# A change to a kernel

A Trainium2 kernel in Tile. Each change is traced through the code before it is run; then its result is given, and at the end why.

## The inputs

From the reference program:

~~~python
D_MODEL = 2048
BATCH = 1
SEQ = 256
DEPTH = 1
N_MEM = 256
ATT_HEAD_DIM = 128
ATT_WIDTH = D_MODEL // 2
ATT_HEADS = ATT_WIDTH // ATT_HEAD_DIM
MOBA_BLOCK = 256
MOBA_TOPK = 3
Q_CHUNK = 64
SGU_WIDTH = D_MODEL // 2
SGU_CHUNK = 128
SGU_GROUP_DIM = 128
SGU_GROUPS = SGU_WIDTH // SGU_GROUP_DIM
MEM_HEADS = 4
MEM_WIDTH = D_MODEL // 2
MEM_HEAD_DIM = MEM_WIDTH // MEM_HEADS
N_BRANCH = 3
DN_ALPHA = (2 * DEPTH) ** 0.25
DN_BETA = (8 * DEPTH) ** -0.25
LN_EPS = 1e-5
IN_WIDTHS = (ATT_WIDTH, ATT_WIDTH, ATT_WIDTH, ATT_WIDTH,
             SGU_WIDTH, SGU_WIDTH, SGU_WIDTH,
             MEM_WIDTH, MEM_WIDTH,
             N_BRANCH * D_MODEL)
kernel_name = 'moba_gmlp_memxattn_gated_hybrid'
_first_inputs = setup_inputs
_narrow_inputs = setup_inputs
~~~

The reference program's inputs, by name, type and shape:

~~~text
x: float32 [1, 256, 2048]
mem: float32 [1, 256, 2048]
w_in: float32 [2048, 15360]
w_mem_k: float32 [2048, 1024]
w_mem_v: float32 [2048, 1024]
w_s: float32 [8, 128, 128]
b_s: float32 [8, 128]
ln_v_g: float32 [1024]
ln_v_b: float32 [1024]
w_branch_attn: float32 [1024, 2048]
w_branch_sgu: float32 [1024, 2048]
w_branch_mem: float32 [1024, 2048]
w_out: float32 [2048, 2048]
ln_g: float32 [2048]
ln_b: float32 [2048]
~~~

## The kernel

This version passes the check below.

~~~python
from contextlib import ExitStack
import concourse.bass as bass
import concourse.tile as tile
from concourse import mybir
from concourse.masks import make_identity
from concourse._compat import with_exitstack
F32 = mybir.dt.float32
F32R = mybir.dt.float32r
AF = mybir.ActivationFunctionType
ALU = mybir.AluOpType
AX = mybir.AxisListType
P = 128
D = 2048
S = 256
W = 1024
KT = D // P
NH = 8
MH = 4
ALPHA = 2.0 ** 0.25
EPS = 1e-5
MASKED = -3.0e38
@with_exitstack
def decoder_layer(ctx, tc, xT, memT, x_tok, w_st, w_mv, w_mk, w_zc, w_qc, w_za, w_qk, w_ug, w_zg,
                  w_br, w_o, w_sT, sgu_bc, ln_g, ln_b, out):
    nc = tc.nc
    const = ctx.enter_context(tc.tile_pool(name="const", bufs=1))
    big = ctx.enter_context(tc.tile_pool(name="big", bufs=1))
    wts = ctx.enter_context(tc.tile_pool(name="wts", bufs=1))
    work = ctx.enter_context(tc.tile_pool(name="work", bufs=2))
    dram = ctx.enter_context(tc.tile_pool(name="dram", bufs=1, space=bass.MemoryType.DRAM))
    psum = ctx.enter_context(tc.tile_pool(name="psum", bufs=1, space=bass.MemoryType.PSUM))
    def w1(name, shape=(P, S)):
        return work.tile(list(shape), F32, tag="w1", name=name, bufs=8)
    def w2(name, shape=(P, 512)):
        return work.tile(list(shape), F32, tag="w2", name=name, bufs=6)
    def snap(name, shape=(P, 512)):
        return work.tile(list(shape), F32, tag="snap", name=name, bufs=5)
    def spill(name, shape, dt=F32):
        return dram.tile(list(shape), dt, tag=name, name=name)
    def new_acc(name):
        return psum.tile([P, 512], F32, tag="acc", name=name, bufs=3)
    def new_sps(name):
        return psum.tile([P, 512], F32, tag="sps", name=name, bufs=3)
    def new_aux(name, shape):
        return psum.tile(list(shape), F32, tag="aux", name=name, bufs=2)
    def split(hi, lo, v):
        nc.scalar.activation(hi, v, AF.Copy)
        nc.vector.tensor_tensor(lo, v, hi.bitcast(F32), op=ALU.subtract)
    late, pending = [], []
    def step(run):
        old = late[:]
        del late[:]
        run()
        for fn in old:
            fn()
    def tick():
        for item in list(pending):
            item.pop(0)()
            if not item:
                pending.remove(item)
    def flush():
        while late:
            step(lambda: None)
        while pending:
            tick()
    chunks, held_at = [], {}
    raw, ready, act_raw = {}, [], {}
    ptr = {"load": 0, "half": 0}
    hold = {}
    loaded = {}
    riders = {}
    def load_chunk(i):
        if 0 < i < 20:
            with tc.issue_after(loaded[i - 1].ins):
                load_one(i)
        else:
            load_one(i)
        for fn in riders.pop(i, ()):
            with tc.issue_after(loaded[i].ins):
                fn()
    def load_one(i):
        if i % 3 == 2 and i < 16 or i >= OUT and (i - OUT) % 3 == 2:
            t = big.tile([P, 2, 1024], F32, tag="vg", name=f"raw{i}")
        else:
            t = wts.tile([P, 2, 1024], F32, tag="raw", name=f"raw{i}", bufs=2)
        raw[i] = t
        if i < 8:
            a = w2(f"mraw{i}", (P, 2, S))
            act_raw[i] = a
            if i == 0:
                for kk in range(2):
                    nc.sync.dma_start(a[:, kk], memT[:, kk])
                    for c in (slice(0, 512), slice(512, 1024)):
                        loaded[i] = nc.sync.dma_start(t[:, kk, c], chunks[i][:, kk, c])
                return
            nc.sync.dma_start(a, memT[:, 2 * i:2 * i + 2, :])
        for h in range(2) if i < 4 else (slice(0, 2),):
            loaded[i] = nc.sync.dma_start(t[:, h], chunks[i][:, h])
    def room_after(i):
        return i - 3 if i <= 16 or i >= OUT + 2 else i - 2
    def load_after(c):
        while ptr["load"] < len(chunks) and room_after(ptr["load"]) <= c:
            ptr["load"] += 1
            load_chunk(ptr["load"] - 1)
    def prep_half():
        i, h = divmod(ptr["half"], 2)
        ptr["half"] += 1
        if i in held_at:
            hi, lo = held_at[i](h)
            split(hi, lo, raw[i][:, h].rearrange("p (k c) -> p k c", c=S))
        else:
            hi = wts.tile([P, 1024], F32R, tag="hi", name=f"hi{i}_{h}", bufs=3)
            lo = wts.tile([P, 1024], F32R, tag="lo", name=f"lo{i}_{h}", bufs=3)
            n = 512 if i == 0 else 1024
            for c in range(0, 1024, n):
                split(hi[:, c:c + n], lo[:, c:c + n], raw[i][:, h, c:c + n])
            ready.append((hi, lo))
        if h == 1:
            del raw[i]
            load_after(i)
    def c_half(ahead=2):
        while len(ready) < ahead + 1 and ptr["half"] < 2 * len(chunks):
            prep_half()
        return ready.pop(0)
    for w in (w_mv, w_mk, w_zc, w_qc):
        chunks += [w[j] for j in range(8)]
    chunks += [w_za[j] for j in range(3)]
    chunks += [w_br[2 * 8 + j] for j in range(8)]
    chunks += [w_za[j] for j in range(3, 8)]
    chunks += [w_qk[j] for j in range(16)]
    chunks += [w_ug[j] for j in range(3)]
    chunks += [w_br[j] for j in range(8)]
    chunks += [w_ug[j] for j in range(3, 8)]
    chunks += [w_zg[j] for j in range(8)]
    chunks += [w_br[8 + j] for j in range(8)]
    def held(i, kh):
        def dst(h):
            k0 = 8 * kh + 4 * h
            if not hold:
                hold[0] = big.tile([P, KT, 2 * S], F32R, tag="hl", name="hold")
                hold[1] = [wts.tile([P, 4, 2 * S], F32R, tag=("rA", "rB")[q % 2], name=f"hold{q}",
                                    bufs=(2, 4)[q % 2]) for q in range(4)]
            t = hold[0][:, k0:k0 + 4] if i == 0 else hold[1][k0 // 4]
            return t[:, :, 0:S], t[:, :, S:2 * S]
        return dst
    OUT = len(chunks)
    for j in range(16):
        chunks.append(w_o[j])
        if j in (4, 7, 10, 13):
            held_at[len(chunks) - 1] = held(*divmod((4, 7, 10, 13).index(j), 2))
    chunks = [c.rearrange("p (h f) -> p h f", h=2) for c in chunks]
    def channels_mm(ps, x, hi, lo, first, last):
        nc.tensor.matmul(ps, hi, x, start=first, stop=False)
        return nc.tensor.matmul(ps[:, S:2 * S], lo, x[:, 0:S], start=False, stop=last)
    def channel_tile(xs, name, fin):
        ps = new_acc(name)
        for h in range(2):
            hi, lo = c_half()
            for k in range(8):
                c = slice(k * P, (k + 1) * P)
                channels_mm(ps, xs(8 * h + k), hi[:, c], lo[:, c], h == 0 and k == 0, h == 1 and k == 7)
            if h == 1:
                def done():
                    fin(ps)
                    tick()
                late.append(done)
            yield
    def joined(out_ap, ps, name):
        lo = w1(f"{name}l")
        nc.scalar.activation(lo, ps[:, S:2 * S], AF.Copy)
        nc.vector.tensor_tensor(out_ap, ps[:, 0:S], lo, op=ALU.add)
    def rstd_of(mv, n, name):
        v = work.tile([P, n], F32, tag="rs_v", name=f"{name}v")
        r = work.tile([P, n], F32, tag="rs_r", name=f"{name}r")
        t = work.tile([P, n], F32, tag="rs_t", name=f"{name}t")
        nc.vector.tensor_scalar(v, mv[:, :, 1], EPS, None, op0=ALU.add)
        nc.scalar.activation(r, v, AF.Sqrt)
        nc.vector.reciprocal(r, r)
        nc.vector.tensor_tensor(t, r, r, op=ALU.mult)
        nc.vector.tensor_tensor(t, t, v, op=ALU.mult)
        nc.vector.tensor_scalar(t, t, -0.5, 1.5, op0=ALU.mult, op1=ALU.add)
        nc.vector.tensor_tensor(r, r, t, op=ALU.mult)
        return r
    zero = const.tile([P, P], F32, name="zero")
    nc.vector.memset(zero, 0.0)
    warm = new_aux("warm", (P, P))
    for i in range(8):
        nc.tensor.matmul(warm, zero, zero, start=True, stop=True)
    ident = const.tile([P, P], F32, name="ident")
    make_identity(nc, ident)
    mask = const.tile([P, 384], F32, name="mask")
    nc.gpsimd.memset(mask, 0.0)
    for c0 in (0, 256):
        nc.gpsimd.affine_select(out=mask[:, c0:c0 + P], in_=mask[:, c0:c0 + P], compare_op=ALU.is_ge,
                                fill=MASKED, base=0, pattern=[[-1, P]], channel_multiplier=1)
    xhl = big.tile([P, KT, 2 * S], F32R, tag="hl", name="xhl")
    xT_v = xT.rearrange("p (f g k) s -> g p f k s", f=2, g=2)
    xhl_v = xhl.rearrange("p (f g k) s -> g p f k s", f=2, g=2)
    xf_d = {(f, g): spill(f"xf{f}_{g}", (P, 4, 2 * P)) for f in (1, 2, 3, 4) for g in range(2)}
    def x_stages():
        X, F = {}, {}
        def load(g):
            def go():
                X[g] = wts.tile([P, 2, 4, S], F32, tag="rB", name=f"X{g}", bufs=4)
                nc.sync.dma_start(X[g], xT_v[g])
            return go
        def parts(g, f):
            return lambda: split(xhl_v[g][:, f, :, 0:S], xhl_v[g][:, f, :, S:2 * S], X[g][:, f])
        def sums(g):
            def go():
                F[g] = [snap(f"F{g}{i}", (P, 4, P)) for i in range(4)]
                a11, a12 = (X[g][:, f, :, 0:P] for f in range(2))
                a21, a22 = (X[g][:, f, :, P:S] for f in range(2))
                s1, s2, s3, s4 = F[g]
                nc.vector.tensor_tensor(s1, a21, a22, op=ALU.add)
                nc.vector.tensor_tensor(s2, s1, a11, op=ALU.subtract)
                nc.vector.tensor_tensor(s3, a11, a21, op=ALU.subtract)
                nc.vector.tensor_tensor(s4, a12, s2, op=ALU.subtract)
            return go
        def sum_parts(g, i):
            def go():
                t = wts.tile([P, 4, 2 * P], F32R, tag="xsf", name=f"xw{g}{i}", bufs=3)
                split(t[:, :, 0:P], t[:, :, P:2 * P], F[g][i])
                late.append(lambda: nc.sync.dma_start(xf_d[i + 1, g], t.bitcast(F32)))
            return go
        return ([load(0), load(1)], [fn for g in range(2) for fn in
                                     [parts(g, 0), parts(g, 1), sums(g)] + [sum_parts(g, i) for i in range(4)]])
    x_loads, x_work = x_stages()
    UNITS = 8
    PRODUCTS = ("M1", "M5", "M6", "M3", "M7", "M4", "M2")
    FORM = {"M5": 1, "M6": 2, "M3": 4, "M7": 3}
    rt, shl, xsf, sp = {}, {}, {}, {}
    def s_load(u, blk, h):
        if u >= UNITS:
            return
        tag, bufs = ("rA", 2) if blk == 0 else ("rB", 4)
        t = wts.tile([P, 2048], F32, tag=tag, name=f"b{blk}_{u}_{h}", bufs=bufs)
        nc.sync.dma_start(t, w_st[u, blk, h])
        rt[u, blk, h] = t
    B11, B12, B22, B21 = range(4)
    def s_sum(s):
        u, r = divmod(s, 14)
        if u >= UNITS:
            return
        p, h = divmod(r, 2)
        other = {"M5": B12, "M6": B22, "M4": B21}.get(PRODUCTS[p])
        if other is not None:
            o = rt[u, B11, h]
            nc.vector.tensor_tensor(o, rt[u, other, h], o, op=ALU.subtract)
    def s_prep(s):
        u, r = divmod(s, 14)
        if u >= UNITS:
            return
        p, h = divmod(r, 2)
        p = PRODUCTS[p]
        if p in FORM:
            t = wts.tile([P, 4, 2 * P], F32R, tag="xsf", name=f"xf{s}", bufs=3)
            nc.sync.dma_start(t.bitcast(F32), xf_d[FORM[p], h])
            xsf[s] = t
        b = lambda blk: rt[u, blk, h]
        sub = lambda o, x, y: nc.vector.tensor_tensor(o, x, y, op=ALU.subtract)
        src = {"M1": B11, "M5": B11, "M6": B11, "M4": B11, "M3": B22, "M7": B12, "M2": B21}[p]
        hi = wts.tile([P, 2048], F32R, tag="shl", name=f"sh{s}", bufs=4)
        lo = wts.tile([P, 2048], F32R, tag="shl", name=f"sl{s}", bufs=4)
        split(hi, lo, b(src))
        shl[s] = (hi, lo)
        if p == "M3":
            sub(b(B12), b(B22), b(B12))
            s_load(u, B21, h)
        elif p == "M7":
            s_load(u + 1, B12, h)
        elif p == "M4":
            s_load(u + 1, B11, h)
        elif p == "M2":
            s_load(u + 1, B22, h)
    def s_stream(finish):
        bank, kept = {}, {}
        def keep(name, ps):
            kept[name] = snap(name)
            nc.scalar.activation(kept[name], ps, AF.Copy)
        def result(u, t, n, ps, name):
            r = kept[name]
            nc.vector.tensor_tensor(r, ps, r, op=ALU.add)
            finish(u, t, n, r)
        def evacuate(u, p):
            if p == "M1":
                keep(f"k1_{u}", bank["b"])
            elif p == "M5":
                keep(f"k5_{u}", bank["d"])
            elif p == "M6":
                keep(f"k6_{u}", bank["b"])
            elif p == "M3":
                result(u, 0, 1, bank["d"], f"k6_{u}")
            elif p == "M7":
                keep(f"k7_{u}", bank["b"])
                result(u, 1, 1, bank["b"], f"k5_{u}")
            elif p == "M4":
                result(u, 1, 0, bank["c"], f"k7_{u}")
            else:
                result(u, 0, 0, bank["a"], f"k1_{u}")
        BANK = {"M1": "b", "M6": "b", "M7": "b", "M5": "d", "M3": "d", "M4": "c", "M2": "a"}
        for s in range(14 * UNITS):
            u, r = divmod(s, 14)
            p, h = divmod(r, 2)
            p = PRODUCTS[p]
            if h == 0 and p in ("M1", "M5", "M4", "M2"):
                bank[BANK[p]] = new_sps(f"s{p}_{u}")
            ps = bank[BANK[p]]
            hi, lo = shl.pop(s)
            for kk in range(4):
                k = 4 * h + kk
                if p in FORM:
                    ah, al = xsf[s][:, kk, 0:P], xsf[s][:, kk, P:2 * P]
                else:
                    k += 0 if p == "M1" else 8
                    t = P if p == "M4" else 0
                    ah, al = xhl[:, k, t:t + P], xhl[:, k, S + t:S + t + P]
                c = slice(kk * 512, (kk + 1) * 512)
                first = h == 0 and kk == 0 and p in ("M1", "M5", "M4", "M2")
                last = h == 1 and kk == 3
                nc.tensor.matmul(ps, ah, hi[:, c], start=first, stop=False, skip_group_check=True)
                nc.tensor.matmul(ps, ah, lo[:, c], start=False, stop=False, skip_group_check=True)
                nc.tensor.matmul(ps, al, hi[:, c], start=False, stop=last, skip_group_check=True)
            xsf.pop(s, None)
            s_sum(s + 3)
            s_prep(s + 2)
            if h == 1:
                late.append(lambda u=u, p=p: evacuate(u, p))
            yield
    memhl = [wts.tile([P, 4, 2 * S], F32R, tag="shl", name=f"memhl{q}", bufs=4) for q in range(4)]
    mem_k = lambda k: memhl[k // 4][:, k % 4, :]
    x_k = lambda k: xhl[:, k, :]
    mv_d = {(t, n): spill(f"mv{t}{n}", (P, 512)) for t in range(2) for n in range(2)}
    mk_d = [spill(f"mk{j}", (P, S)) for j in range(8)]
    def store(dst, src):
        late.append(lambda: nc.sync.dma_start(dst, src))
    def mem_values():
        ps = [[new_acc(f"mv{t}{n}") if t + n < 2 else new_sps(f"mv{t}{n}") for n in range(2)] for t in range(2)]
        for kp in range(8):
            if kp == 0:
                load_after(-1)
            a = act_raw.pop(kp)
            n = 1 if kp == 0 else 2
            for c in range(0, 2, n):
                k = 2 * kp + c
                d = memhl[k // 4][:, k % 4:k % 4 + n]
                split(d[:, :, 0:S], d[:, :, S:2 * S], a[:, c:c + n])
            for kk in range(2):
                k = 2 * kp + kk
                hi, lo = c_half(1 if k == 0 else 2)
                xh, xl = ([mem_k(k)[:, o + t * P:o + (t + 1) * P] for t in range(2)] for o in (0, S))
                for t in range(2):
                    for lhs, rhs in ((xh[t], hi), (xh[t], lo), (xl[t], hi)):
                        for n in range(2):
                            nc.tensor.matmul(ps[t][n], lhs, rhs[:, n * 512:(n + 1) * 512],
                                             start=(k == 0 and rhs is hi and lhs is xh[t]),
                                             stop=(k == KT - 1 and lhs is xl[t]))
                yield
        def evacuate():
            for t in range(2):
                for n in range(2):
                    v = w2(f"mvs{t}{n}")
                    if n:
                        nc.scalar.activation(v, ps[t][n], AF.Copy)
                    else:
                        nc.vector.tensor_copy(v, ps[t][n])
                    store(mv_d[t, n], v)
        late.append(evacuate)
    def mem_keys():
        for j in range(8):
            def fin(ps, j=j):
                v = w1(f"mk{j}")
                joined(v, ps, f"mk{j}")
                store(mk_d[j], v)
            yield from channel_tile(mem_k, f"mk{j}", fin)
    def run(gen):
        left = [True]
        def go():
            left[0] = next(gen, "end") != "end"
        while left[0]:
            step(go)
            yield
    first = lambda blk, h: lambda: s_load(0, blk, h)
    riders.update({4: [x_loads[0]], 6: [x_loads[1]], 9: [first(B12, 0)], 11: [first(B12, 1)],
                   13: [first(B11, 0)], 14: [first(B11, 1)], 16: [first(B22, 0)], 17: [first(B22, 1)]})
    for _ in run(mem_values()):
        pass
    for i, _ in enumerate(run(mem_keys())):
        if x_work:
            x_work.pop(0)()
    while x_work:
        x_work.pop(0)()
        step(lambda: None)
    s_prep(0)
    s_prep(1)
    s_sum(2)
    yhl = {}
    def new_y(b):
        yhl[b] = big.tile([P, NH, 2 * S], F32R, tag="y", name=f"yhl{b}")
    def put_y(b, j, y):
        split(yhl[b][:, j, 0:S], yhl[b][:, j, S:2 * S], y)
    def gate_tiles(w, func, d, tiles=range(8)):
        for j in tiles:
            def fin(ps, j=j):
                v = w1(f"{w}{j}")
                joined(v, ps, f"{w}{j}")
                nc.scalar.activation(v, v, func)
                store(d[j], v)
            yield from channel_tile(x_k, f"{w}{j}", fin)
    szc_d, sza_d, gu_d = ([spill(f"{n}{j}", (P, S)) for j in range(8)] for n in ("szc", "sza", "gu"))
    MSC = float(2 * P) ** -0.5
    def mem_head(h, q):
        st = {}
        def fetch():
            st["k"] = w2(f"mkh{h}", (P, 2, S))
            st["v"] = w2(f"mvh{h}", (P, 2, S))
            for kk in range(2):
                nc.sync.dma_start(st["k"][:, kk], mk_d[2 * h + kk])
            for t in range(2):
                nc.sync.dma_start(st["v"][:, t], mv_d[t, h // 2][:, (h % 2) * S:(h % 2 + 1) * S])
        def scores():
            ps = new_aux(f"ms{h}", (P, 2, S))
            for t in range(2):
                for kk in range(2):
                    nc.tensor.matmul(ps[:, t], q[kk][:, t * P:(t + 1) * P], st["k"][:, kk],
                                     start=(t == 0 and kk == 0), stop=(t == 1 and kk == 1), skip_group_check=True)
            mx = work.tile([P, 2], F32, tag="mx", name=f"mmx{h}")
            sm = work.tile([P, 2], F32, tag="sm", name=f"msm{h}")
            nc.vector.tensor_reduce(mx, ps, axis=AX.X, op=ALU.max)
            nc.vector.tensor_scalar(mx, mx, -MSC, None, op0=ALU.mult)
            p = w2(f"mp{h}", (P, 2, S))
            for t in range(2):
                nc.scalar.activation(p[:, t], ps[:, t], AF.Exp, bias=mx[:, t:t + 1], scale=MSC,
                                     accum_out=sm[:, t:t + 1])
            nc.vector.reciprocal(sm, sm)
            for t in range(2):
                nc.scalar.activation(p[:, t], p[:, t], AF.Copy, scale=sm[:, t:t + 1])
            st["p"] = p
        def transposes():
            ps = new_aux(f"mpt{h}", (P, 2, S))
            for mi in range(2):
                for t in range(2):
                    nc.tensor.transpose(ps[:, mi, t * P:(t + 1) * P], st["p"][:, t, mi * P:(mi + 1) * P], ident)
            st["pt"] = w2(f"mptT{h}", (P, 2, S))
            nc.scalar.activation(st["pt"], ps, AF.Copy)
            st["z"] = [w1(f"szc{h}{dt}") for dt in range(2)]
            for dt in range(2):
                nc.sync.dma_start(st["z"][dt], szc_d[2 * h + dt])
        def values():
            ps = new_aux(f"mo{h}", (P, 2, S))
            for dt in range(2):
                for mi in range(2):
                    nc.tensor.matmul(ps[:, dt], st["v"][:, mi, dt * P:(dt + 1) * P], st["pt"][:, mi],
                                     start=(dt == 0 and mi == 0), stop=(dt == 1 and mi == 1), skip_group_check=True)
            for dt in range(2):
                y = st["z"][dt]
                nc.vector.tensor_tensor(y, ps[:, dt], y, op=ALU.mult)
                put_y(2, 2 * h + dt, y)
        return fetch, [scores, transposes, values]
    def mem_attention():
        for h in range(MH):
            q = [w1(f"qc{h}{kk}") for kk in range(2)]
            fetch, stages = mem_head(h, q)
            fetch()
            for kk in range(2):
                def fin(ps, kk=kk, q=q):
                    joined(q[kk], ps, f"qc{h}{kk}")
                yield from channel_tile(x_k, f"qc{h}_{kk}", fin)
            late.append(lambda stages=stages: pending.append(stages))
    SC = float(P) ** -0.5
    va_d = {(t, n): spill(f"va{t}{n}", (P, 512)) for t in range(2) for n in range(2)}
    def moba_head(h, q, k):
        st = {}
        def scores():
            ps = new_aux(f"s{h}", (P, 384))
            nc.tensor.matmul(ps[:, 0:P], q[:, 0:P], k[:, 0:P], start=True, stop=False, skip_group_check=True)
            nc.tensor.matmul(ps[:, P:384], q[:, P:S], k, start=False, stop=True, skip_group_check=True)
            p = w2(f"p{h}", (P, 384))
            nc.vector.scalar_tensor_tensor(p, ps, SC, mask, op0=ALU.mult, op1=ALU.add)
            mx = work.tile([P, 2], F32, tag="mx", name=f"mx{h}")
            sm = work.tile([P, 2], F32, tag="sm", name=f"sm{h}")
            for i, sl in enumerate((slice(0, P), slice(P, 384))):
                nc.vector.tensor_reduce(mx[:, i:i + 1], p[:, sl], axis=AX.X, op=ALU.max, negate=True)
            for i, sl in enumerate((slice(0, P), slice(P, 384))):
                nc.scalar.activation(p[:, sl], p[:, sl], AF.Exp, bias=mx[:, i:i + 1], scale=1.0,
                                     accum_out=sm[:, i:i + 1])
            nc.vector.reciprocal(sm, sm)
            for i, sl in enumerate((slice(0, P), slice(P, 384))):
                nc.scalar.activation(p[:, sl], p[:, sl], AF.Copy, scale=sm[:, i:i + 1])
            st["p"] = p
            st["v"], st["z"] = w1(f"vah{h}", (P, 2, P)), w1(f"sza{h}")
            for t in range(2):
                nc.sync.dma_start(st["v"][:, t], va_d[t, h // 4][:, (h % 4) * P:(h % 4 + 1) * P])
            nc.sync.dma_start(st["z"], sza_d[h])
        def transposes():
            ps = new_aux(f"pt{h}", (P, 384))
            for i in range(3):
                nc.tensor.transpose(ps[:, i * P:(i + 1) * P], st["p"][:, i * P:(i + 1) * P], ident)
            st["pt"] = w2(f"ptT{h}", (P, 384))
            nc.scalar.activation(st["pt"], ps, AF.Copy)
        def values():
            ps = new_aux(f"o{h}", (P, S))
            nc.tensor.matmul(ps, st["v"][:, 0], st["pt"][:, 0:S], start=True, stop=False, skip_group_check=True)
            nc.tensor.matmul(ps[:, P:S], st["v"][:, 1], st["pt"][:, S:384], start=False, stop=True,
                             skip_group_check=True)
            y = st["z"]
            nc.vector.tensor_tensor(y, ps, y, op=ALU.mult)
            put_y(0, h, y)
        return [scores, transposes, values]
    def block_attention():
        for h in range(NH):
            q, k = w1(f"qT{h}"), w1(f"kT{h}")
            for t, n in ((q, "q"), (k, "k")):
                def fin(ps, t=t, n=n):
                    joined(t, ps, f"{n}{h}")
                yield from channel_tile(x_k, f"{n}{h}", fin)
            late.append(lambda h=h, q=q, k=k: pending.append(moba_head(h, q, k)))
    vg = [None]
    vstat = {}
    def sgu_norm():
        v = vg[0]
        vst = work.tile([P, 2, 2, 6], F32, tag="vst", name="vst")
        vmv = work.tile([P, 2, 2], F32, tag="vmv", name="vmv")
        def first():
            for t in range(2):
                for n in range(2):
                    c = slice(n * 512, (n + 1) * 512)
                    nc.scalar.activation(v[:, t, c], v[:, t, c], AF.Gelu_apprx_tanh)
                    nc.vector.bn_stats(vst[:, t, n], v[:, t, c])
        def second():
            for t in range(2):
                nc.vector.bn_aggr(vmv[:, t], vst[:, t].rearrange("p a b -> p (a b)"))
            vr = rstd_of(vmv, 2, "vg")
            for t in range(2):
                nc.vector.tensor_scalar(v[:, t], v[:, t], vmv[:, t, 0:1], vr[:, t:t + 1], op0=ALU.subtract,
                                        op1=ALU.mult)
        return [first, second]
    def sgu_gate(j):
        st = {}
        def fetch():
            st["c"] = w2(f"sc{j}", (P, 3, P))
            st["w"] = w1(f"ws{j}", (P, P))
            st["u"] = w1(f"gu{j}")
            nc.sync.dma_start(st["c"], sgu_bc[j].partition_broadcast(P))
            nc.sync.dma_start(st["w"], w_sT[:, j * P:(j + 1) * P])
            nc.sync.dma_start(st["u"], gu_d[j])
            nc.gpsimd.affine_select(out=st["w"], in_=st["w"], compare_op=ALU.is_ge,
                                    fill=0.0, base=0, pattern=[[1, P]], channel_multiplier=-1)
        def scale():
            v = vg[0][:, :, j * P:(j + 1) * P]
            for i, op in ((0, ALU.mult), (1, ALU.add)):
                nc.vector.tensor_tensor(v, v, st["c"][:, i][:, None, :].to_broadcast([P, 2, P]), op=op)
        def mix(z):
            ps = new_aux(f"mix{j}", (P, 2, P))
            for c in range(2):
                nc.tensor.matmul(ps[:, c], vg[0][:, c, j * P:(j + 1) * P], st["w"], start=(c == 0), stop=(c == 1),
                                 skip_group_check=True)
            m = w1(f"m{j}", (P, 2, P))
            nc.vector.tensor_tensor(m, ps, st["c"][:, 2][:, None, :].to_broadcast([P, 2, P]), op=ALU.add)
            m2 = m.rearrange("p c t -> p (c t)")
            nc.vector.tensor_tensor(m2, m2, st["u"], op=ALU.mult)
            nc.vector.tensor_tensor(m2, m2, z, op=ALU.mult)
            put_y(1, j, m2)
        return fetch, scale, mix
    def gating():
        for j in range(8):
            fetch, scale, mix = sgu_gate(j)
            fetch()
            def fin(ps, j=j, scale=scale, mix=mix):
                scale()
                z = w1(f"zg{j}")
                joined(z, ps, f"zg{j}")
                nc.scalar.activation(z, z, AF.Silu)
                pending.append([lambda: None, lambda: mix(z)])
            yield from channel_tile(x_k, f"zg{j}", fin)
    gl_d = {(b, t, n): spill(f"gl{b}{t}{n}", (P, 512)) for b in range(3) for t in range(2) for n in range(4)}
    mc_d = {(i, t, n): spill(f"mc{i}{t}{n}", (P, 512)) for i in range(2) for t in range(2) for n in range(4)}
    mhl = []
    def gated_branch(b, order):
        for n in range(4):
            ps = [new_acc(f"b{b}_{n}{t}") for t in range(2)]
            g, prev = {}, {}
            for t in range(2):
                g[t] = w2(f"sg{b}{t}{n}")
                nc.sync.dma_start(g[t], gl_d[b, t, n])
                nc.scalar.activation(g[t], g[t], AF.Sigmoid)
            for half in range(4):
                hi, lo = c_half()
                for kk in range(2):
                    k = 2 * half + kk
                    c = slice(kk * 512, (kk + 1) * 512)
                    for t in range(2):
                        yh, yl = (yhl[b][:, k, o + t * P:o + (t + 1) * P] for o in (0, S))
                        nc.tensor.matmul(ps[t], yh, hi[:, c], start=(k == 0), stop=False)
                        nc.tensor.matmul(ps[t], yh, lo[:, c], start=False, stop=False)
                        nc.tensor.matmul(ps[t], yl, hi[:, c], start=False, stop=(k == 7))
                if half == 3:
                    late.append(lambda n=n, ps=ps, g=g: gated(b, order, n, ps, g))
                elif n == 0:
                    late.append(tick)
                yield
    def gated(b, order, n, ps, g):
        for t in range(2):
            if order:
                prev = w2(f"mp{b}{t}{n}")
                nc.sync.dma_start(prev, mc_d[order - 1, t, n])
            nc.vector.tensor_tensor(g[t], ps[t], g[t], op=ALU.mult)
            if order:
                nc.vector.tensor_tensor(g[t], g[t], prev, op=ALU.add)
            if order < 2:
                store(mc_d[order, t, n], g[t])
            else:
                pending.append([lambda t=t: merged(n, t, g[t])])
        tick()
    def merged(n, t, m):
        if t == 0:
            mhl.append(wts.tile([P, 4, 2 * S], F32R, tag="shl", name=f"mhl{n}", bufs=4))
        ps = new_aux(f"mT{n}{t}", (P, 4, P))
        for i in range(4):
            nc.tensor.transpose(ps[:, i], m[:, i * P:(i + 1) * P], ident)
        split(mhl[n][:, :, t * P:(t + 1) * P], mhl[n][:, :, S + t * P:S + (t + 1) * P], ps)
    def s_finish(u, t, n, r):
        if u in GATES:
            b, half = GATES[u]
            store(gl_d[b, t, 2 * half + n], r)
        elif u == 2:
            store(va_d[t, n], r)
        else:
            if vg[0] is None:
                vg[0] = big.tile([P, 2, W], F32, tag="vg", name="vg")
            nc.scalar.activation(vg[0][:, t, n * 512:(n + 1) * 512], r, AF.Copy)
            if (t, n) == (0, 0):
                pending.append(sgu_norm())
    GATES = {0: (2, 0), 1: (2, 1), 3: (0, 0), 4: (0, 1), 6: (1, 0), 7: (1, 1)}
    def classic():
        yield from gate_tiles("zc", AF.Silu, szc_d)
        new_y(2)
        yield from mem_attention()
        yield from gate_tiles("za", AF.Silu, sza_d, range(3))
        yield from gated_branch(2, 0)
        yield from gate_tiles("za", AF.Silu, sza_d, range(3, 8))
        new_y(0)
        yield from block_attention()
        yield from gate_tiles("ug", AF.Gelu_apprx_tanh, gu_d, range(3))
        yield from gated_branch(0, 1)
        yield from gate_tiles("ug", AF.Gelu_apprx_tanh, gu_d, range(3, 8))
        new_y(1)
        yield from gating()
        yield from gated_branch(1, 2)
    S_STEPS = 14 * UNITS
    KINDS = ([(16, 1.2), (16, 1.75), (6, 1.2), (16, 1.3), (10, 1.2), (32, 1.65), (6, 1.9), (16, 1.8), (10, 1.4),
              (16, 1.9), (16, 1.9)])
    C_COST = [cost for n, cost in KINDS for _ in range(n)]
    DUE = {38: 14, 46: 28, 64: 42, 102: 56, 110: 70, 126: 84, 144: 98, 152: 112}
    S_COST = 3.2
    def pace(share):
        plan, busy, time, s = [], 0.0, 0.0, 0
        for i, cost in enumerate(C_COST):
            busy, time, n = busy + cost, time + 2.35, 0
            lag = max(busy - share * time, -2.0)
            busy = share * time + lag
            while i >= 4 and s < S_STEPS and n < 2 and (busy + S_COST <= share * (time + 2.25) or
                                                        any(i + 3 >= at and s < due for at, due in DUE.items())):
                busy, time, s, n = busy + S_COST, time + 2.25, s + 1, n + 1
            plan.append(n)
        return plan, s
    share = 0.80
    while pace(share)[1] < S_STEPS or sum(pace(share)[0][:148]) < S_STEPS:
        share += 0.005
    plan = pace(share)[0]
    cs, ss = classic(), s_stream(s_finish)
    for i, _ in enumerate(run(cs)):
        for _ in range(plan[i] if i < len(plan) else 0):
            step(lambda: next(ss))
    flush()
    xres = big.tile([P, 2, D], F32, tag="y", name="xres")
    nc.sync.dma_start(xres, x_tok.rearrange("t p d -> p t d"))
    g_bc = wts.tile([P, D], F32, tag="rB", name="g_bc", bufs=4)
    nc.sync.dma_start(g_bc, ln_g.partition_broadcast(P))
    b_bc = wts.tile([P, D], F32, tag="rB", name="b_bc", bufs=4)
    nc.sync.dma_start(b_bc, ln_b.partition_broadcast(P))
    fst = work.tile([P, 2, 8, 6], F32, tag="fst", name="fst", bufs=1)
    def out_mm(ps, t, k, hi, lo, n, first, last):
        m = mhl[k // 4][:, k % 4]
        mh, ml = m[:, t * P:(t + 1) * P], m[:, S + t * P:S + (t + 1) * P]
        nc.tensor.matmul(ps[:, 0:n], mh, hi, start=first, stop=False)
        nc.tensor.matmul(ps[:, 0:n], mh, lo, start=False, stop=False)
        nc.tensor.matmul(ps[:, 0:n], ml, hi, start=False, stop=last)
    def residual(ps, t, c0, n):
        r = xres[:, t, c0:c0 + n]
        nc.vector.scalar_tensor_tensor(r, r, ALPHA, ps[:, 0:n], op0=ALU.mult, op1=ALU.add)
        for c in range(c0, c0 + n, 256):
            nc.vector.bn_stats(fst[:, t, c // 256], xres[:, t, c:c + 256])
    def normalise(t):
        mv2 = work.tile([P, 1, 2], F32, tag="fmv", name=f"fmv{t}")
        nc.vector.bn_aggr(mv2[:, 0], fst[:, t].rearrange("p a b -> p (a b)"))
        rs = rstd_of(mv2, 1, f"f{t}")
        for c0, n in ((0, 512), (512, 512), (1024, 512), (1536, 256), (1792, 256)):
            c = slice(c0, c0 + n)
            r = xres[:, t, c]
            nc.vector.scalar_tensor_tensor(r, r, mv2[:, 0, 0:1], g_bc[:, c], op0=ALU.subtract, op1=ALU.mult)
            nc.vector.scalar_tensor_tensor(r, r, rs[:, 0:1], b_bc[:, c], op0=ALU.mult, op1=ALU.add)
            nc.sync.dma_start(out[t, :, c], r)
    for n in range(3):
        ps = [new_acc(f"o{n}_{t}") for t in range(2)]
        for kq in range(8):
            hi, lo = c_half()
            for kk in range(2):
                k = 2 * kq + kk
                c = slice(kk * 512, (kk + 1) * 512)
                for t in range(2):
                    out_mm(ps[t], t, k, hi[:, c], lo[:, c], 512, k == 0, k == KT - 1)
        for t in range(2):
            residual(ps[t], t, n * 512, 512)
    for t in range(2):
        for i, c0 in enumerate((1536, 1792)):
            ps = new_sps(f"o{3 + i}_{t}")
            for k in range(KT):
                v = hold[0][:, k] if i == 0 else hold[1][k // 4][:, k % 4]
                out_mm(ps, t, k, v[:, 0:S], v[:, S:2 * S], S, k == 0, k == KT - 1)
            residual(ps, t, c0, S)
        normalise(t)
_ARGS = ['xT', 'memT', 'x_tok', 'w_st', 'w_mv', 'w_mk', 'w_zc', 'w_qc', 'w_za', 'w_qk', 'w_ug', 'w_zg',
         'w_br', 'w_o', 'w_sT', 'sgu_bc', 'ln_g', 'ln_b']
def _layout(inputs):
    import numpy as np
    a = {n: np.asarray(v) for n, v in inputs.items()}
    def act_t(v):
        return v[0].T.reshape(KT, P, S).transpose(1, 0, 2)
    def stat(w):
        k, n = w.shape
        return w.reshape(k // P, P, n // P, P).transpose(2, 1, 0, 3).reshape(n // P, P, k)
    def mov(w):
        return w.reshape(8, 2, P, W).transpose(0, 2, 1, 3).reshape(8, P, 2 * W)
    def blocks(w):
        b = w.reshape(2, 2, 4, P, 2, 512).transpose(0, 4, 1, 3, 2, 5).reshape(2, 2, 2, P, D)
        return np.stack([b[0, 0], b[0, 1], b[1, 1], b[1, 0]])
    w_in = a["w_in"]
    col = lambda i, n=W: w_in[:, i * W:i * W + n]
    q, k = stat(col(0)), stat(col(1))
    br = [a[n].reshape(2, 4, P, 4, 512).transpose(3, 0, 2, 1, 4).reshape(8, P, D)
          for n in ("w_branch_attn", "w_branch_sgu", "w_branch_mem")]
    wide = a["w_out"][:, :1536].reshape(4, 4, P, 3, 512).transpose(3, 0, 2, 1, 4).reshape(12, P, D)
    narrow = a["w_out"][:, 1536:].reshape(2, 8, P, 2, S).transpose(3, 0, 2, 1, 4).reshape(4, P, D)
    w_o = [wide[:4], narrow[:1], wide[4:6], narrow[1:2], wide[6:8], narrow[2:3], wide[8:10], narrow[3:], wide[10:]]
    gate = lambda b, half: col(9 + 2 * b + half)
    return {
        "xT": act_t(a["x"]),
        "memT": act_t(a["mem"]),
        "x_tok": a["x"].reshape(2, P, D),
        "w_st": np.stack([blocks(w) for w in (gate(2, 0), gate(2, 1), col(2), gate(0, 0), gate(0, 1), col(5),
                                              gate(1, 0), gate(1, 1))]),
        "w_mv": mov(a["w_mem_v"]),
        "w_mk": stat(a["w_mem_k"]),
        "w_zc": stat(col(8)),
        "w_qc": stat(col(7)),
        "w_za": stat(col(3)),
        "w_qk": np.stack([q, k], 1).reshape(16, P, D),
        "w_ug": stat(col(4)),
        "w_zg": stat(col(6)),
        "w_br": np.concatenate(br, 0),
        "w_o": np.concatenate(w_o, 0),
        "w_sT": a["w_s"].transpose(2, 0, 1).reshape(P, W),
        "sgu_bc": np.stack([v.reshape(8, P) for v in (a["ln_v_g"], a["ln_v_b"], a["b_s"])], 1),
        "ln_g": a["ln_g"],
        "ln_b": a["ln_b"],
    }
def kernel(**inputs):
    import numpy as _np
    import concourse.bacc as _bacc
    import concourse.tile as _tile
    from concourse import mybir as _mybir
    from concourse.bass_utils import run_bass_kernel_spmd as _run
    nc = _bacc.Bacc("TRN2", target_bir_lowering=False, num_devices=1, dynamic_dma_scratch_size=1024)
    laid = _layout(inputs)
    arrays, args = {}, []
    for name in _ARGS:
        v = _np.ascontiguousarray(laid[name])
        arrays[f"in_{name}_dram"] = v
        args.append(nc.dram_tensor(f"in_{name}_dram", v.shape, _mybir.dt.from_np(v.dtype), kind="ExternalInput").ap())
    args.append(nc.dram_tensor("out_0_dram", (2, P, D), F32, kind="ExternalOutput").ap())
    with _tile.TileContext(nc, schedule_with_timeline_sim=True) as tc:
        decoder_layer(tc, *args)
    r = _run(nc, [arrays], core_ids=[0])
    return _np.asarray(r.results[0]["out_0_dram"]).reshape(1, S, D)
~~~

## The check

Each version is built for the chip and then run in the instruction-level simulator with its race detector on. The run must end, and the outputs must be finite and agree with the reference within bounds. A version can fail by a data race, a semaphore race, a deadlock, NaN or inf, wrong values, a read of memory that it has not written, or a refusal by the build. The simulator fills memory that was never written with NaN and refuses most reads of bytes that still belong to an earlier tile. Tile gives a tile its slot at its first write; tiles of one tag take their slots in the order in which the code first writes them, while other ready work may be reordered; a deadlock over slots is found when the kernel is built. The race detector takes semaphore waits and drains, with what follows from them, as order. Queue order serves between TensorE's matmuls and transposes, except in the row-tile case below; on another engine it does not order a compute instruction's write after an earlier compute instruction's read, whatever the distance. It also counts as data races, when nothing orders them, two engines on one PSUM bank and 32-partition quadrant, reads included; two matmuls from different row tiles of one tiling mode into one bank and quadrant; and two Pool instructions in which different Q7 cores both read or both write the same 16 partitions, the cores being counted from each operand's start partition. A wait on an engine's compute instruction covers its earlier compute instructions. Most reads of SBUF or PSUM bytes last written under another tensor's name are refused, padding included.

## Change 1, to the kernel above

~~~diff
--- before.py
+++ after.py
@@ -20,7 +20,7 @@
 EPS = 1e-5
 MASKED = -3.0e38
 @with_exitstack
-def decoder_layer(ctx, tc, xT, memT, x_tok, w_st, w_mv, w_mk, w_zc, w_qc, w_za, w_qk, w_ug, w_zg,
+def decoder_layer(ctx, tc, xT, memT, x_tok, w_st, w_mv, w_mk, w_zc, w_qc, w_za, w_qk, w_zg,
                   w_br, w_o, w_sT, sgu_bc, ln_g, ln_b, out):
     nc = tc.nc
     const = ctx.enter_context(tc.tile_pool(name="const", bufs=1))
@@ -128,10 +128,9 @@
     chunks += [w_br[2 * 8 + j] for j in range(8)]
     chunks += [w_za[j] for j in range(3, 8)]
     chunks += [w_qk[j] for j in range(16)]
-    chunks += [w_ug[j] for j in range(3)]
+    chunks += [w_zg[j] for j in range(3)]
     chunks += [w_br[j] for j in range(8)]
-    chunks += [w_ug[j] for j in range(3, 8)]
-    chunks += [w_zg[j] for j in range(8)]
+    chunks += [w_zg[j] for j in range(3, 8)]
     chunks += [w_br[8 + j] for j in range(8)]
     def held(i, kh):
         def dst(h):
@@ -226,7 +225,7 @@
         return ([load(0), load(1)], [fn for g in range(2) for fn in
                                      [parts(g, 0), parts(g, 1), sums(g)] + [sum_parts(g, i) for i in range(4)]])
     x_loads, x_work = x_stages()
-    UNITS = 8
+    UNITS = 9
     PRODUCTS = ("M1", "M5", "M6", "M3", "M7", "M4", "M2")
     FORM = {"M5": 1, "M6": 2, "M3": 4, "M7": 3}
     rt, shl, xsf, sp = {}, {}, {}, {}
@@ -407,7 +406,8 @@
                 nc.scalar.activation(v, v, func)
                 store(d[j], v)
             yield from channel_tile(x_k, f"{w}{j}", fin)
-    szc_d, sza_d, gu_d = ([spill(f"{n}{j}", (P, S)) for j in range(8)] for n in ("szc", "sza", "gu"))
+    szc_d, sza_d, szg_d = ([spill(f"{n}{j}", (P, S)) for j in range(8)] for n in ("szc", "sza", "szg"))
+    gu_d = {(t, n): spill(f"gu{t}{n}", (P, 4, P)) for t in range(2) for n in range(2)}
     MSC = float(2 * P) ** -0.5
     def mem_head(h, q):
         st = {}
@@ -538,12 +538,13 @@
     def sgu_gate(j):
         st = {}
         def fetch():
-            st["c"] = w2(f"sc{j}", (P, 3, P))
-            st["w"] = w1(f"ws{j}", (P, P))
+            sc = w2(f"sc{j}", (P, 4, P))
+            st["c"], st["w"] = sc[:, 0:3], sc[:, 3]
             st["u"] = w1(f"gu{j}")
             nc.sync.dma_start(st["c"], sgu_bc[j].partition_broadcast(P))
             nc.sync.dma_start(st["w"], w_sT[:, j * P:(j + 1) * P])
-            nc.sync.dma_start(st["u"], gu_d[j])
+            for t in range(2):
+                nc.sync.dma_start(st["u"][:, t * P:(t + 1) * P], gu_d[t, j // 4][:, j % 4])
             nc.gpsimd.affine_select(out=st["w"], in_=st["w"], compare_op=ALU.is_ge,
                                     fill=0.0, base=0, pattern=[[1, P]], channel_multiplier=-1)
         def scale():
@@ -558,19 +559,29 @@
             m = w1(f"m{j}", (P, 2, P))
             nc.vector.tensor_tensor(m, ps, st["c"][:, 2][:, None, :].to_broadcast([P, 2, P]), op=ALU.add)
             m2 = m.rearrange("p c t -> p (c t)")
-            nc.vector.tensor_tensor(m2, m2, st["u"], op=ALU.mult)
             nc.vector.tensor_tensor(m2, m2, z, op=ALU.mult)
             put_y(1, j, m2)
-        return fetch, scale, mix
+        def both(z):
+            nc.vector.tensor_tensor(z, z, st["u"], op=ALU.mult)
+        return fetch, scale, both, mix
     def gating():
-        for j in range(8):
-            fetch, scale, mix = sgu_gate(j)
+        def behind(j):
+            fetch, scale, both, mix = sgu_gate(j)
             fetch()
-            def fin(ps, j=j, scale=scale, mix=mix):
+            z = w1(f"szg{j}")
+            nc.sync.dma_start(z, szg_d[j])
+            pending.append([lambda: (scale(), both(z)), lambda: mix(z)])
+        for j in range(3, 8):
+            fetch, scale, both, mix = sgu_gate(j)
+            fetch()
+            if j < 6:
+                late.append(lambda j=j: behind(j - 3))
+            def fin(ps, j=j, scale=scale, both=both, mix=mix):
                 scale()
                 z = w1(f"zg{j}")
                 joined(z, ps, f"zg{j}")
                 nc.scalar.activation(z, z, AF.Silu)
+                both(z)
                 pending.append([lambda: None, lambda: mix(z)])
             yield from channel_tile(x_k, f"zg{j}", fin)
     gl_d = {(b, t, n): spill(f"gl{b}{t}{n}", (P, 512)) for b in range(3) for t in range(2) for n in range(4)}
@@ -625,13 +636,22 @@
             store(gl_d[b, t, 2 * half + n], r)
         elif u == 2:
             store(va_d[t, n], r)
+        elif u == 6:
+            late.append(lambda: channel_major(t, n, r))
         else:
             if vg[0] is None:
                 vg[0] = big.tile([P, 2, W], F32, tag="vg", name="vg")
             nc.scalar.activation(vg[0][:, t, n * 512:(n + 1) * 512], r, AF.Copy)
             if (t, n) == (0, 0):
                 pending.append(sgu_norm())
-    GATES = {0: (2, 0), 1: (2, 1), 3: (0, 0), 4: (0, 1), 6: (1, 0), 7: (1, 1)}
+    def channel_major(t, n, r):
+        ps = new_aux(f"uT{t}{n}", (P, 4, P))
+        for i in range(4):
+            nc.tensor.transpose(ps[:, i], r[:, i * P:(i + 1) * P], ident)
+        v = w2(f"uv{t}{n}", (P, 4, P))
+        nc.scalar.activation(v, ps, AF.Gelu_apprx_tanh)
+        store(gu_d[t, n], v)
+    GATES = {0: (2, 0), 1: (2, 1), 3: (0, 0), 4: (0, 1), 7: (1, 0), 8: (1, 1)}
     def classic():
         yield from gate_tiles("zc", AF.Silu, szc_d)
         new_y(2)
@@ -641,17 +661,16 @@
         yield from gate_tiles("za", AF.Silu, sza_d, range(3, 8))
         new_y(0)
         yield from block_attention()
-        yield from gate_tiles("ug", AF.Gelu_apprx_tanh, gu_d, range(3))
+        yield from gate_tiles("zg", AF.Silu, szg_d, range(3))
         yield from gated_branch(0, 1)
-        yield from gate_tiles("ug", AF.Gelu_apprx_tanh, gu_d, range(3, 8))
         new_y(1)
         yield from gating()
         yield from gated_branch(1, 2)
     S_STEPS = 14 * UNITS
-    KINDS = ([(16, 1.2), (16, 1.75), (6, 1.2), (16, 1.3), (10, 1.2), (32, 1.65), (6, 1.9), (16, 1.8), (10, 1.4),
-              (16, 1.9), (16, 1.9)])
+    KINDS = ([(16, 1.2), (16, 1.75), (6, 1.2), (16, 1.3), (10, 1.2), (32, 1.65), (6, 1.9), (16, 1.8), (10, 2.2),
+              (16, 1.9)])
     C_COST = [cost for n, cost in KINDS for _ in range(n)]
-    DUE = {38: 14, 46: 28, 64: 42, 102: 56, 110: 70, 126: 84, 144: 98, 152: 112}
+    DUE = {38: 14, 46: 28, 64: 42, 102: 56, 110: 70, 114: 84, 118: 98, 128: 112, 136: 126}
     S_COST = 3.2
     def pace(share):
         plan, busy, time, s = [], 0.0, 0.0, 0
@@ -665,7 +684,7 @@
             plan.append(n)
         return plan, s
     share = 0.80
-    while pace(share)[1] < S_STEPS or sum(pace(share)[0][:148]) < S_STEPS:
+    while pace(share)[1] < S_STEPS or sum(pace(share)[0][:134]) < S_STEPS:
         share += 0.005
     plan = pace(share)[0]
     cs, ss = classic(), s_stream(s_finish)
@@ -720,7 +739,7 @@
                 out_mm(ps, t, k, v[:, 0:S], v[:, S:2 * S], S, k == 0, k == KT - 1)
             residual(ps, t, c0, S)
         normalise(t)
-_ARGS = ['xT', 'memT', 'x_tok', 'w_st', 'w_mv', 'w_mk', 'w_zc', 'w_qc', 'w_za', 'w_qk', 'w_ug', 'w_zg',
+_ARGS = ['xT', 'memT', 'x_tok', 'w_st', 'w_mv', 'w_mk', 'w_zc', 'w_qc', 'w_za', 'w_qk', 'w_zg',
          'w_br', 'w_o', 'w_sT', 'sgu_bc', 'ln_g', 'ln_b']
 def _layout(inputs):
     import numpy as np
@@ -748,7 +767,7 @@
         "xT": act_t(a["x"]),
         "memT": act_t(a["mem"]),
         "x_tok": a["x"].reshape(2, P, D),
-        "w_st": np.stack([blocks(w) for w in (gate(2, 0), gate(2, 1), col(2), gate(0, 0), gate(0, 1), col(5),
+        "w_st": np.stack([blocks(w) for w in (gate(2, 0), gate(2, 1), col(2), gate(0, 0), gate(0, 1), col(5), col(4),
                                               gate(1, 0), gate(1, 1))]),
         "w_mv": mov(a["w_mem_v"]),
         "w_mk": stat(a["w_mem_k"]),
@@ -756,7 +775,6 @@
         "w_qc": stat(col(7)),
         "w_za": stat(col(3)),
         "w_qk": np.stack([q, k], 1).reshape(16, P, D),
-        "w_ug": stat(col(4)),
         "w_zg": stat(col(6)),
         "w_br": np.concatenate(br, 0),
         "w_o": np.concatenate(w_o, 0),
~~~

### Trace

1. The diff in order.
- Signature, `_ARGS` and `_layout` lose `w_ug`. `w_st` gets nine entries, with `col(4)` at index 6.
- Chunks: three `w_zg`, eight `w_br`, five `w_zg`, eight `w_br`. `UNITS` becomes 9.
- DRAM: new `szg_d`; `gu_d` becomes four tiles (P,4,P).
- `sgu_gate`: one w2 tile (P,4,P) holds constants and `w`; `u` comes by two DMAs; new `both`; `mix` loses one multiply.
- `gating`: channels 3..7 in the loop, 0..2 through `behind` (w1, w2, pending).
- `s_finish`: unit 6 goes to `channel_major` (tags aux and w2).
- `GATES`, `classic`, `KINDS`, `DUE` and the bound 134 move.

2. Names and units. `w_st` is (2,0),(2,1),col2,(0,0),(0,1),col5,col4,(1,0),(1,1). `GATES` maps 7 and 8 to branch 1, `u == 2` is va, 6 is the u projection, and 5 falls to `vg`. Every index is matched, and `_ARGS` agrees with the signature.

3. Chunk order against consumers. After mv 8 and mk 8 come zc 8, qc 8, za 3, br(2) 8, za 5, qk 16, zg 3, br(0) 8, zg 5, br(1) 8: `OUT` is 88. `classic` consumes in that order, two halves per chunk: 16+16+6+16+10+32+6+16+10+16 = 144 steps, equal to the `KINDS` total. Gating starts at index 118, the last branch at 128.

4. Does the plan deliver producers before reads? In `pace`, a classic step gains 2.35·share − cost and a stream step costs 3.2 − 2.25·share. At share 1.035 the gain through index 132 is about 107.6, giving 123 steps. Index 133 can add two, so 125 < 126 and the loop goes on. At 1.04 the stream cost is 0.86. Gains after index 63, 95, 101, 117, 127 are about 65.0, 90.4, 93.7, 104.0, 106.4, that is 75, 105, 108, 120, 123 steps. Step 126 comes near index 131. All `DUE` values are met early, so the plan holds.

5. DRAM reads. Unit 6 is steps 84..97, near indices 75 to 90. Its chain is evacuate, then `late.append(lambda: channel_major(...))`, then the store: three further steps. First `gu_d` read is `fetch` of channel 3 at 118, far later. `gl_d` of unit 7 is read at 128 and its steps end at 111, near index 105. `gl_d` of unit 8 is read at 136. With the last step near 131, evacuation and store are emitted by about 133. `szg_d` is stored by about 103 and read from 118. No read precedes its writer.

6. Layout of u. `r` is tokens by 512 channels, and `transpose(ps[:, i], r[:, i*P:(i+1)*P], ident)` gives channels by tokens. Reader: `gu_d[t, j // 4][:, j % 4]` into `u[:, t*P:(t+1)*P]`. For j=5: n=1, i=1, channels 640..767, correct. Gelu comes after the transpose, which does not alter elements. `m·(z·u)` equals the former product up to rounding.

7. `channel_major` resources. aux (P,4,P) is 2 KiB, one bank, as the Trainium skill's PSUM page limits. TensorE writes it and ScalarE reads it through the tracked tile. The transposes come one step later, so `r` (snap) lives a little longer. At k7 the snap tiles live are at most k1, k5, k6, k7: four of five. At the next unit k1, at most the last result and its predecessor remain. Its w2 tile joins p and ptT in block attention, under six.

8. Are w1's eight slots enough in gating? Follow 118 onward.
- 118: u3. 119: u0, szg0.
- 120: u4, then done3 writes zg3l and zg3; `both` frees u3; tick runs scale and `both` of 0, freeing u0.
- 121: u1, szg1.
- 122: u5, then zg4l, zg4. Live: szg0, zg3, u1, szg1, u4, u5, zg4l, zg4 = 8, exactly full. Next zg4l and u4 are freed, m0 makes seven, and mix0 and mix3 free z's; the tick also frees u1.
- 124: szg1, zg4, u5, u2, szg2, u6, zg5l, zg5 = 8 again, then the same frees.
- From 126 no `behind` remains and the count falls.
Extra stream steps run `late` earlier, possibly before the next fetch, which lowers the count. The first-write order never needs a ninth slot.

9. w2 in gating: the sc tiles live until `mix`. At 122: sc0, sc3, sc1, sc4, sc5 = 5; at 124: sc1, sc4, sc2, sc5, sc6 = 5. At 118 g0, g1, two prev, sc3, and then sc0 give at most 6. At 128: sc6, sc7, g0, g1. The limit of six holds.

10. Are all of yhl[1] written before the branch reads them? Mixes: 0 and 3 at 122, 1 and 4 at 124, 2 and 5 at 126, 6 at 128. Channel 7: done at 128 pops the empty stage, and the tick at 129 mixes. Reads of k: 0,1 at 128; 2,3 at 129; 4,5 at 130; 6,7 at 131. Each write is emitted first. `new_y(1)` takes the slot of yhl[0], whose last matmul is emitted at 117.

11. The shared sc tile. Constants fill columns 0:3 and `w` column 3 by DMA, then `affine_select` on Pool rewrites column 3. `mix` reads both. All are in SBUF, 128 partitions, and dependencies go through the tile. `sc[:, 3]` is (P,P), as the select's pattern needs. The first-operand shapes of `scale` are unchanged.

12. Does mhl take a shl slot too early? merged(0,0) comes from `gated` at 131 or 132. The final `s_prep` is made at step 123, near index 127, so no later shl request of the stream follows it. The bound 134 leaves more room than the old 148, but the computed plan does not use it. The remaining shl readers are plain matmuls that free their slots.

13. The vg tag. vg is first written near index 70; raw14 was consumed in mem_keys. raw90 loads after the prep of chunk 87, near index 141, while mix 7 is at 129. `scale` follows `sgu_norm`, which ticked in block attention. `hold` takes xhl's slot only after `flush`.

14. Weighing. No step ended in a fault. The riskiest new access is the w1 allocation in gating, exactly eight of eight at 122 and 124; it is closed by `both` and `mix` releasing u and z before each next request. Next is the `gu_d` read at 118, closed by the plan's early unit 6. The forecast is that this version passes, with small doubt over slot order.

Verdict before the run: it passes the check (chance of passing: 84 in 100).

### Result

The version passed the check. It also gave the right result on a Trainium2 chip.

## Why change 1 passed

A near version deadlocked:

~~~text
DeadlockException: Deadlock detected!
Tile raw90_7464 (needed by I-7465, InstDMACopy from kernel.py::98) is waiting for a slot of tag 'vg' of pool 'big' (bufs=1); all of that tag's slots are held by vg_4337.
Tile sc6_6895 (needed by I-6898, InstDMACopy from kernel.py::544) is waiting for a slot of tag 'w2' of pool 'work' (bufs=6); all of that tag's slots are held by sc0_6684, sc1_6778, sc2_6860, sc3_6629, sc4_6718, sc5_6788.
Tile szg1_6786 (needed by I-6787, InstDMACopy from kernel.py::571) is waiting for a slot of tag 'w1' of pool 'work' (bufs=8); all of that tag's slots are held by gu0_6686, gu1_6780, gu3_6631, gu4_6720, szg0_6692, ws1_6779, ws4_6719, zg3_6749.
[cut]
~~~

From that version to this one:

~~~diff
--- before.py
+++ after.py
@@ -539,6 +539,6 @@
         st = {}
         def fetch():
-            st["c"] = w2(f"sc{j}", (P, 3, P))
-            st["w"] = w1(f"ws{j}", (P, P))
+            sc = w2(f"sc{j}", (P, 4, P))
+            st["c"], st["w"] = sc[:, 0:3], sc[:, 3]
             st["u"] = w1(f"gu{j}")
             nc.sync.dma_start(st["c"], sgu_bc[j].partition_broadcast(P))
@@ -560,25 +560,27 @@
             nc.vector.tensor_tensor(m, ps, st["c"][:, 2][:, None, :].to_broadcast([P, 2, P]), op=ALU.add)
             m2 = m.rearrange("p c t -> p (c t)")
-            nc.vector.tensor_tensor(m2, m2, st["u"], op=ALU.mult)
             nc.vector.tensor_tensor(m2, m2, z, op=ALU.mult)
             put_y(1, j, m2)
-        return fetch, scale, mix
+        def both(z):
+            nc.vector.tensor_tensor(z, z, st["u"], op=ALU.mult)
+        return fetch, scale, both, mix
     def gating():
         def behind(j):
-            fetch, scale, mix = sgu_gate(j)
+            fetch, scale, both, mix = sgu_gate(j)
             fetch()
             z = w1(f"szg{j}")
             nc.sync.dma_start(z, szg_d[j])
-            pending.append([scale, lambda: mix(z)])
+            pending.append([lambda: (scale(), both(z)), lambda: mix(z)])
         for j in range(3, 8):
-            fetch, scale, mix = sgu_gate(j)
+            fetch, scale, both, mix = sgu_gate(j)
             fetch()
             if j < 6:
                 late.append(lambda j=j: behind(j - 3))
-            def fin(ps, j=j, scale=scale, mix=mix):
+            def fin(ps, j=j, scale=scale, both=both, mix=mix):
                 scale()
                 z = w1(f"zg{j}")
                 joined(z, ps, f"zg{j}")
                 nc.scalar.activation(z, z, AF.Silu)
+                both(z)
                 pending.append([lambda: None, lambda: mix(z)])
             yield from channel_tile(x_k, f"zg{j}", fin)
~~~

The tightest new place is tag `w1` (bufs=8) in `gating`. At step 121 the near version's code order calls for `szg1` while `gu3`, `gu0`, `szg0`, `gu4`, `zg3`, `ws4`, `ws1` and `gu1` are held, the eight in its message. `ws0` and `ws3` are absent, likely because the matmuls in `mix` had already read them. The gate tiles stayed held because `mix` multiplied by `st["u"]` only after writing `m`, and `m0` comes behind `szg1` in the tag's order. That closes the cycle. `sc6` waiting behind `sc0` to `sc5`, and `raw90` behind `vg`, likely follow from the same stuck mixes.

Two edits open it. `st["c"], st["w"] = sc[:, 0:3], sc[:, 3]` takes `w` out of `w1`. `both`, with `nc.vector.tensor_tensor(z, z, st["u"], op=ALU.mult)`, reads `u` before `m` exists, so `gu3` and `gu0` are released at 120. With `szg1` placed, only `szg0`, `zg3`, `gu4`, `gu1` and `szg1` are live. The peak is eight, at 122 and 124, before `m0` or `m1` is asked for. The deciding rule, slots in first-write order within a tag, comes from the check's text. Either edit alone: not run.

The trace in hindsight. The forecast was right, and by the right cause. Step 8 decided it: the recount gives the same eight at 122 (`szg0`, `zg3`, `u1`, `szg1`, `u4`, `u5`, `zg4l`, `zg4`) and eight at 124. Step 9's five `sc` tiles at both points also hold, as do the 144 steps of step 3, the 125 against 126 at share 1.035 of step 4 and the order of the mixes in step 10. Step 10 leaves out the stream steps, which run `late` again: by the plan they bring mixes 2 and 5 to 125 and mix 7 to 128, each one index earlier than it says, and its conclusion stands. The result settles the stated doubt over slot order, and the chip run gave the right values as well. Steps 4, 5, 12 and 13 used approximate indices, which recounting supports.

To carry over. When a change interleaves a second chain of tiles into a tag, list the live tiles at each first write in code order, and check that, when they fill the tag's slots, some release does not depend on a tile requested later in that tag.
